# A change to a kernel

A Trainium2 kernel in Tile. Each change is traced through the code before it is run; then its result is given, and at the end why.

## The inputs

From the reference program:

~~~python
D_MODEL = 2048
BATCH = 1
SEQ = 256
DEPTH = 1
ATT_HEADS = 16
ATT_KV_HEADS = 2
HEAD_DIM = 64
ATT_WIDTH = ATT_HEADS * HEAD_DIM
KV_WIDTH = ATT_KV_HEADS * HEAD_DIM
GROUP = ATT_HEADS // ATT_KV_HEADS
WINDOW = 128
BLOCK = 128
ROT_DIM = HEAD_DIM // 4
ROPE_THETA = 500000.0
HG_HEADS = 8
HG_EXPAND = 128
HG_HEAD_V = 128
HG_F_WIDTH = HG_HEADS * HG_EXPAND
HG_V_WIDTH = HG_HEADS * HG_HEAD_V
CHUNK = 64
N_LB = DEPTH + 1
FFN_HIDDEN = ((8 * D_MODEL // 3 + 255) // 256) * 256
N_MOD = 6
IN_COLS = ATT_WIDTH + 2 * KV_WIDTH + 2 * HG_F_WIDTH + 2 * HG_V_WIDTH + 2 * D_MODEL
EPS = 1e-6
DEPTH_2 = 2
N_MIXERS = 2
GRID_W = 64
N_META = 16
NORM_EPS = 1e-6
ATTN_HEADS = 16
ATTN_KV_HEADS = 8
ATTN_GROUP = ATTN_HEADS // ATTN_KV_HEADS
ATTN_HEAD_DIM = 128
ATTN_WIDTH = ATTN_HEADS * ATTN_HEAD_DIM
ATTN_KV_WIDTH = ATTN_KV_HEADS * ATTN_HEAD_DIM
ATTN_IN = 2 * ATTN_WIDTH + 2 * ATTN_KV_WIDTH
Q_BLOCK = 128
ROPE_THETA_2 = 10000.0
ROPE_AXIS_DIM = ATTN_HEAD_DIM // 2
GLA_HEADS = 4
def setup_inputs(seed=0):
    out = dict(first_inputs(seed))
    for name, value in second_inputs(seed + 1).items():
        if name != "x":
            out[name + "_2"] = value
    return out
def setup_inputs(seed=0):
    import zlib
    import numpy as np
    out = dict(_drawn_inputs(seed))
    spreads = {}
    factors = {'hg_lower_bounds': 2.785,
     'attn_q_norm_2': 8.0,
     'attn_k_norm_2': 8.0,
     'gla_o_norm_2': 26.086,
     'post_norm_2': 2.746}
    for name, (base, spread) in spreads.items():
        noise = np.random.default_rng([zlib.crc32(name.encode()), seed]).standard_normal(out[name].shape)
        drawn = base * np.exp(spread * noise) if base else spread * noise
        out[name] = __import__('jax').numpy.asarray(drawn.astype(out[name].dtype))
    for name, factor in factors.items():
        out[name] = (out[name] * factor).astype(out[name].dtype)
    return out
~~~

## The kernel

This version passes the check below. Parts that the changes do not touch are left out, as marked.

~~~python
from contextlib import ExitStack
import concourse.bass as bass
import concourse.tile as tile
from concourse import mybir
from concourse._compat import with_exitstack
F32 = mybir.dt.float32
F32R = mybir.dt.float32r
I32 = mybir.dt.int32
U8 = mybir.dt.uint8
AF = mybir.ActivationFunctionType
ALU = mybir.AluOpType
AX = mybir.AxisListType
PSUM = bass.MemoryType.PSUM
D = 2048
S = 256
META = 16
T2 = S + META
KT = D // 128
HID = 5632
FGROUPS = [16, 16, 12]
CW = 1024
KG = [2, 2, 4, 4, 4]
G1 = 28
GF = 6
G2 = 6
TF = S + 2
LAG2 = 2
NSLOT = 22
NT1 = 13
NT2 = 4
NRAW = 5
NHOLD = 5
NSPLIT = 3
_VCOLS = {}
# ... lines 35 to 40 left out
NVEC = _n
_FCOLS = {}
# ... lines 43 to 47 left out
NFC = _n
NUC = 8 * 128 + 64
def _tile_chunks(ap, nk):
    kc = nk if nk <= 8 else nk // 2
    return [ap[:, k0 * 128:(k0 + kc) * 128] for k0 in range(0, nk, kc)]
# ... lines 53 to 76 left out
def body(ctx, tc, a, out, dbg=None):
    nc = tc.nc
    ctx.enter_context(tc.manual_schedule())
    cst = ctx.enter_context(tc.tile_pool(name="cst", bufs=1))
    wraw = ctx.enter_context(tc.tile_pool(name="wraw", bufs=NRAW))
    whp = ctx.enter_context(tc.tile_pool(name="whp", bufs=NSPLIT))
    wlp = ctx.enter_context(tc.tile_pool(name="wlp", bufs=NSPLIT))
    sm = ctx.enter_context(tc.tile_pool(name="sm", bufs=4))
    slp = ctx.enter_context(tc.tile_pool(name="slp", bufs=NSLOT))
    t1p = ctx.enter_context(tc.tile_pool(name="t1p", bufs=NT1))
    t2p = ctx.enter_context(tc.tile_pool(name="t2p", bufs=NT2))
    ps = ctx.enter_context(tc.tile_pool(name="ps", bufs=8, space=PSUM))
    def bank(name):
        return ps.tile([128, 512], F32, tag="b", name=name)
    def slot(name, dt=F32):
        return slp.tile([128, 4 * T2], dt, tag="s", name=name)
    def slot4(name, dt=F32):
        return slot(name, dt)[:, :4 * S].rearrange("p (a t) -> p a t", a=4)
    def tiles(name, n, T, dt=F32):
        sl = {}
        class Lazy:
            def __getitem__(self, i):
                if i // 4 not in sl:
                    sl[i // 4] = slot(f"{name}{i // 4}", dt)
                return sl[i // 4][:, (i % 4) * T:(i % 4 + 1) * T]
            def two(self, i):
                return sl[i // 4][:, (i % 4) * T:(i % 4 + 2) * T].rearrange(
                    "p (a t) -> p a t", a=2)
        return Lazy()
    def t1(name="t1", T=S):
        return t1p.tile([128, T2], F32, tag="t", name=name)[:, :T]
    def t2(name="t2", n=2, T=S):
        return t2p.tile([128, 2 * T2], F32, tag="t", name=name)[:, :n * T].rearrange(
            "p (a t) -> p a t", a=n)
    def small(name, n):
        return sm.tile([128, n], F32, tag=name, name=name)
    tt = nc.vector.tensor_tensor
    stt = nc.vector.scalar_tensor_tensor
    ts = nc.vector.tensor_scalar
    act = nc.scalar.activation
    def dump(name, ap):
        if dbg and name in dbg:
            nc.sync.dma_start(out=dbg[name], in_=ap)
    vec = cst.tile([128, NVEC], F32, name="vec")
    fc = cst.tile([128, NFC], F32, name="fc")
    uc = cst.tile([128, NUC], U8, name="uc")
    nc.scalar.dma_start(out=vec, in_=a["vec"])
    nc.scalar.dma_start(out=fc, in_=a["fc"])
    def load_x():
        xs = [slot("x") for _ in range(KT // 4)]
        for i, t in enumerate(xs):
            nc.sync.dma_start(out=t, in_=a["xt"][i])
        return [xs[k // 4][:, (k % 4) * T2:(k % 4 + 1) * T2] for k in range(KT)]
    x = load_x()
    def V(name, i=0, n=1):
        o, w = _VCOLS[name]
        return vec[:, o + i:o + i + n]
    def C(name, i=0, n=None):
        o, w = _FCOLS[name]
        n = w - i if n is None else n
        return fc[:, o + i:o + i + n]
    ident = C("ident")
    ones = C("ones")
    identr = cst.tile([128, 128], F32R, name="identr")
    maskr = cst.tile([128, 2 * 128], F32R, name="maskr")
    hh = [cst.tile([128, T2], F32R, name=f"hh{k}") for k in range(KT)]
    hl = [cst.tile([128, T2], F32R, name=f"hl{k}") for k in range(KT)]
    mod = cst.tile([128, 6 * KT], F32, name="mod")
    ada2 = cst.tile([128, 1], F32, name="ada2")
    gcol = cst.tile([128, 4, KT], F32, name="gcol")
    r2 = cst.tile([128, T2], F32, name="r2")
    plan = _plan(a)
    raws, splits = {}, {}
    ptr = dict(dma=0, hi=0, lo=0, use=0)
    def dma_chunks(upto):
        while ptr["dma"] < min(upto, len(plan)):
            i = ptr["dma"]
            n = plan[i].shape[1]
            raws[i] = wraw.tile([128, CW], F32, tag="raw", name="raw")
            nc.sync.dma_start(out=raws[i][:, :n], in_=plan[i])
            ptr["dma"] += 1
    def split_hi(upto):
        while ptr["hi"] < min(upto, len(plan)):
            i = ptr["hi"]
            n = plan[i].shape[1]
            dma_chunks(i + 1)
            wh = whp.tile([128, CW], F32R, tag="wh", name="wh")
            nc.scalar.copy(wh[:, :n], raws[i][:, :n])
            splits[i] = [wh, None]
            ptr["hi"] += 1
    def split_lo(upto):
        while ptr["lo"] < min(upto, len(plan)):
            i = ptr["lo"]
            n = plan[i].shape[1]
            split_hi(i + 1)
            wl = wlp.tile([128, CW], F32R, tag="wl", name="wl")
            tt(out=wl[:, :n], in0=raws.pop(i)[:, :n], in1=splits[i][0][:, :n].bitcast(F32),
               op=ALU.subtract)
            splits[i][1] = wl
            ptr["lo"] += 1
    def next_chunk():
        i = ptr["use"]
        ptr["use"] += 1
        split_lo(i + 1)
        split_hi(i + NSPLIT)
        return splits.pop(i)
    def later_chunks():
        i = ptr["use"]
        split_lo(i + NSPLIT - 1)
        split_hi(i + NSPLIT)
        dma_chunks(i + NSPLIT + 1)
    def mm3(o, wh, wl, xh, xl, first, last, skip=False):
        kw = dict(skip_group_check=True) if skip else {}
        nc.tensor.matmul(o, lhsT=wh, rhs=xh, start=first, stop=False, **kw)
        nc.tensor.matmul(o, lhsT=wh, rhs=xl, start=False, stop=False, **kw)
        nc.tensor.matmul(o, lhsT=wl, rhs=xh, start=False, stop=last, **kw)
    bg = []
    st_ = dict(credit=0.0, quota=0.0, rate=0.0)
    def spawn(gen, name=None):
        bg.append((name, gen))
    def advance(item):
        try:
            return next(item[1])
        except StopIteration:
            bg.remove(item)
            return 0.0
    def bg_step(budget, width=14):
        st_["credit"] = min(st_["credit"] + budget, 2.5)
        for item in list(bg)[:width]:
            if st_["credit"] <= 0:
                break
            st_["credit"] -= advance(item)
        st_["quota"] = min(st_["quota"] + st_["rate"], 4.0)
        if st_["quota"] >= 1.0:
            st_["quota"] -= 1.0
            st_["credit"] -= later_step()
    done = set()
    def until(*keys):
        while any(k not in done for k in keys):
            yield 0.0
    held = dict(n=0, most=NHOLD)
    def acquire(n):
        while held["n"] + n > held["most"]:
            yield 0.0
        held["n"] += n
    def release(n):
        held["n"] -= n
    def finish(*names):
        while any(n in names for n, _ in bg):
            bg_step(2.0, 8)
    def run(nk, hi, lo, T, evac, n):
        acc = bank("acc")
        kc = nk if nk <= 8 else nk // 2
        for k0 in range(0, nk, kc):
            wh, wl = next_chunk()
            for kk in range(kc):
                ks = slice(kk * 128, (kk + 1) * 128)
                k = k0 + kk
                mm3(acc[:, :T], wh[:, ks], wl[:, ks], hi(k), lo(k), k == 0, k == nk - 1)
            later_chunks()
            budget = kc * T * 3 / 2400.0 - kc * 128 / 960.0 - 0.07
            if k0 + kc == nk:
                budget -= evac(n, acc[:, :T]) or 0.0
            bg_step(budget)
    def rsqrt(v, r, t):
        ts(out=t.bitcast(I32), in0=v.bitcast(I32), scalar1=1, scalar2=None,
           op0=ALU.arith_shift_right)
        ts(out=r.bitcast(I32), in0=t.bitcast(I32), scalar1=-1, scalar2=0x5F3759DF,
           op0=ALU.mult, op1=ALU.add)
        for _ in range(3):
            stt(out=t, in0=r, scalar=-0.5, in1=v, op0=ALU.mult, op1=ALU.mult)
            tt(out=t, in0=t, in1=r, op=ALU.mult)
            stt(out=r, in0=t, scalar=1.5, in1=r, op0=ALU.add, op1=ALU.mult)
    def blocks(T):
        return [(o, min(128, T - o)) for o in range(0, T, 128)]
    def mean_eps(v, src, T, w, width):
        nf = T // 128 * w
        ts(out=v[:, :nf], in0=src[:, :nf], scalar1=1.0 / width, scalar2=1e-6, op0=ALU.mult,
           op1=ALU.add)
        m = T % 128
        if m:
            ts(out=v[:m, nf:nf + w], in0=src[:m, nf:nf + w], scalar1=1.0 / width, scalar2=1e-6,
               op0=ALU.mult, op1=ALU.add)
    def rstd_rows(acc, T, width):
        bl = blocks(T)
        n = len(bl)
        st = bank("st")
        v, r, w = small("rv", 4), small("rr", 4), small("rw", 4)
        for i, (o, m) in enumerate(bl):
            nc.tensor.matmul(st[:m, i:i + 1], lhsT=acc[:, o:o + m], rhs=ones[:, 0:1], start=True,
                             stop=True)
        if T % 128:
            nc.vector.memset(v, 1.0)
        mean_eps(v, st, T, 1, width)
        rsqrt(v[:, :n], r[:, :n], w[:, :n])
        dg = t2("dg", 3, 128)
        for i, (o, m) in enumerate(bl):
            ts(out=dg[:m, i, :m], in0=ident[:m, :m], scalar1=r[:m, i:i + 1], scalar2=None,
               op0=ALU.mult)
        yield 1.3
        rb = bank("rb")
        for i, (o, m) in enumerate(bl):
            nc.tensor.matmul(rb[:, o:o + m], lhsT=ones[:m, :], rhs=dg[:m, i, :m], start=True,
                             stop=True)
        return rb
    def now(gen):
        while True:
            try:
                next(gen)
            except StopIteration as e:
                return e.value
    def rstd_heads(ss, nh, T, back=True):
        bl = blocks(T)
        c = t1("rc", T)[:nh]
        nc.scalar.copy(c, ss[:nh, :T])
        yield 0.0
        qt = bank("qt")
        v, r, w = small("hv", 24), small("hr", 24), small("hw", 24)
        n = len(bl) * nh
        if T % 128:
            nc.vector.memset(v[:, :n], 1.0)
        for i, (o, m) in enumerate(bl):
            nc.tensor.transpose(qt[:m, i * nh:(i + 1) * nh], c[:, o:o + m], ident[:nh, :nh])
        mean_eps(v, qt, T, nh, 128)
        rsqrt(v[:, :n], r[:, :n], w[:, :n])
        yield 1.0
        if not back:
            return r
        bk = bank("rbk")
        for i, (o, m) in enumerate(bl):
            nc.tensor.transpose(bk[:nh, o:o + m], r[:m, i * nh:(i + 1) * nh], ident[:m, :m])
        c = t1("rc", T)[:nh]
        nc.scalar.copy(c, bk[:nh, :T])
        yield 0.0
        return c
    def pair(hi, lo, t, scale=None):
        if scale is None:
            nc.scalar.copy(hi, t)
        else:
            nc.scalar.mul(hi, t, scale)
        yield 0.0
        pair_lo(hi, lo, t, scale)
        yield 0.34
    def pair_lo(hi, lo, t, scale=None):
        if scale is None:
            tt(out=lo, in0=t, in1=hi.bitcast(F32), op=ALU.subtract)
        else:
            stt(out=lo, in0=t, scalar=scale, in1=hi.bitcast(F32), op0=ALU.mult, op1=ALU.subtract)
    ada_raw = []
    ada_todo = []
    def modv(s, j, n=1):
        return mod[:, s * KT + j:s * KT + j + n]
    def unit_first(j0, g):
        def view(t):
            return t[:, :2 * KT].rearrange("p (s j) -> p s j", s=2)[:, :, j0:j0 + g].rearrange(
                "p s (b q) -> p s b q", b=2)
        return dict(w=g * 64, view=view, j0=j0, g=g)
    def ada_take():
        return wraw.tile([128, CW], F32, tag="raw", name="araw")
    def ada_load(take=ada_take):
        if ada_todo:
            u, k = ada_todo.pop(0)
            raw = take()
            cs = slice(u["j0"] * 128, (u["j0"] + u["g"]) * 128)
            nc.sync.dma_start(out=raw[:, :4 * u["w"]].rearrange("p (s d) -> p s d", s=2),
                              in_=a["w_ada"][k][:, :, cs])
            ada_raw.append((u, k, raw))
    def ada_use():
        u, k, raw = ada_raw.pop(0)
        w = u["w"]
        if k == 0:
            u["bank"] = bank("ada")
        for i in range(4):
            nc.tensor.matmul(u["bank"][32 * i:32 * i + 32, :w],
                             lhsT=V("c", k).to_broadcast([128, 32]),
                             rhs=raw[:, i * w:(i + 1) * w], start=(k == 0), stop=(k == KT - 1),
                             skip_group_check=True)
        return u if k == KT - 1 else None
# ... lines 355 to 371 left out
    def later_load():
        if later_todo:
            s, j, half = later_todo.pop(0)
            raw = wraw.tile([128, CW], F32, tag="raw", name="araw")
            nc.sync.dma_start(out=raw, in_=a["w_adat"][(s - 2) * KT + j, :,
                                                       half * CW:(half + 1) * CW])
            later_raw.append((s, j, half, raw))
    def later_use():
        s, j, half, raw = later_raw.pop(0)
# ... lines 381 to 387 left out
        g = {2: (1, "gqm", 0.0), 4: (2, "gpf", 1.0), 5: (3, "gqf", 0.0)}.get(s)
        if g is not None:
            stt(out=gcol[:, g[0], j:j + 1], in0=m, scalar=g[2], in1=V(g[1], j), op0=ALU.add,
                op1=ALU.mult)
    def later_sets(*sets):
        if not cb:
            cb.extend(slot("cb")[:, :CW] for _ in range(2))
            for i in range(2):
                nc.sync.dma_start(
                    out=cb[i], in_=a["c"][i * CW:(i + 1) * CW].partition_broadcast(128))
        later_todo.extend((s, j, h) for s in sets for j in range(KT) for h in range(2))
    def later_step():
        cost = 0.0
        if later_raw:
            later_use()
            cost = 1.3
        later_load()
        return cost
    def later_finish():
        while later_todo or later_raw:
            later_step()
    def shift_columns():
        for j in range(KT):
            nc.scalar.copy(hh[j][:, S:TF], modv(3, j).to_broadcast([128, 2]))
        yield 0.0
        for j in range(KT):
            tt(out=hl[j][:, S:TF], in0=modv(3, j).to_broadcast([128, 2]),
               in1=hh[j][:, S:TF].bitcast(F32), op=ALU.subtract)
            if j % 4 == 3:
                yield 0.3
    R = slice(META, T2)
    P = [slot4(f"P{g}") for g in range(2)]
# ... lines 420 to 423 left out
    def to_tokens(t, dst, key=None):
        vt = bank("vt")
        for b in range(2):
            nc.tensor.transpose(vt[:, b * 128:(b + 1) * 128], t[:, b * 128:(b + 1) * 128], ident)
        nc.scalar.copy(dst, vt[:, :256].rearrange("p (b d) -> p b d", b=2))
        done.add(key)
        yield 0.0
    def first_place(n):
        if n >= 24:
            n -= 24
            return pair_of(qr, n), aq_pair(n)
        kind, g = ((0, 0), (0, 1), (1, 0), (2, 0), (1, 1), (2, 1))[n // 4]
        i = n % 4
        t = (P, qh, ih)[kind][g][:, i:i + 2]
        return t, (f_pair, q_pair, i_pair)[kind](g, i, t)
    def pair_of(tl, n):
        tl[n]
        return tl.two(n)
    def f_pair(g, i, t):
        yield 0.0
        act(out=t, in_=t, func=AF.Sigmoid)
        done.add(("f", g, i))
        yield 0.0
    def q_pair(g, i, t):
        yield 0.0
        th = t2("th")
        act(out=th, in_=t, func=AF.Tanh, scale=0.5)
        yield 0.0
        stt(out=t, in0=th, scalar=1.0, in1=t, op0=ALU.add, op1=ALU.mult)
        done.add(("q", g, i))
        yield 0.6
    def i_pair(g, i, t):
        yield 0.0
        if i == 0:
            vtok[g] = slot(f"vtok{g}")[:, :1024].rearrange("p (h b d) -> p h b d", h=4, b=2)
        yield from to_tokens(t[:, 0], vtok[g][:, i], None)
        yield from to_tokens(t[:, 1], vtok[g][:, i + 1], ("i", g, i))
    def aq_pair(n):
        yield 0.0
        yield from rope1(n, qr[n], qr[n])
        yield from rope1(n + 1, qr[n + 1], qr[n + 1])
    hgn2 = cst.tile([128, 1], F32, name="hgn2")
    gon2 = cst.tile([128, 4], F32, name="gon2")
    hpi = cst.tile([128, 1], F32, name="hpi")
    lbt = cst.tile([128, 5, 8], F32, name="lbt")
# ... lines 469 to 492 left out
    def angles():
# ... lines 494 to 509 left out
        act(out=cos1, in_=trn, func=AF.Sin, scale=-1.0, bias=hpi)
        done.add("angles")
        yield 0.0
    H1 = (lambda k: hh[k][:, :S]), (lambda k: hl[k][:, :S])
    def win(evac, n):
        run(KT, H1[0], H1[1], S, evac, n)
    ohh, ohl = tiles("ohh", 8, S, F32R), tiles("ohl", 8, S, F32R)
    oah, oal = tiles("oah", 8, S, F32R), tiles("oal", 8, S, F32R)
    def hgrn(g):
# ... lines 519 to 528 left out
        S0 = slot("S0")[:, :1024].rearrange("p (h b t) -> p h b t", h=4, b=2)
        nc.gpsimd.memset(S0, 0.0)
        yield 0.8
        act(out=key, in_=Pg, func=AF.Copy, scale=-1.0, bias=1.0)
        act(out=Pg, in_=Pg, func=AF.Ln)
        dump(f"logf{g}", Pg)
        yield 0.0
        def scores(lhs, rhs):
            out_ = []
            for pr in range(2):
                sb = bank("hgs")
                for i in range(4):
                    hd, b = pr * 2 + i // 2, i % 2
                    sl = slice(b * 128, (b + 1) * 128)
                    nc.tensor.matmul(sb[:, i * 128:(i + 1) * 128], lhsT=lhs[:, hd, sl],
                                     rhs=rhs[:, hd, sl], start=True, stop=True)
                out_.append(sb)
            return out_
        def put(lev, banks):
            m = uc[:, lev * 128:(lev + 1) * 128].unsqueeze(1).to_broadcast([128, 4, 128])
            for pr, sb in enumerate(banks):
                nc.vector.copy_predicated(
                    S0[:, pr * 2:pr * 2 + 2].rearrange("p h b t -> p (h b) t"), m,
                    sb.rearrange("p (a t) -> p a t", a=4))
        pend = None
        for lev in range(8):
            h = 1 << lev
            n = 4 * S // (2 * h)
            spl = lambda t: t.rearrange("p a (n two h) -> p (a n) two h", two=2, h=h)
            Pv, qv, kv = spl(Pg), spl(q), spl(key)
            last = Pv[:, :, 0, h - 1:h].to_broadcast([128, n, h])
            if lev:
                pend = (lev - 1, scores(Rt, Rt))
            else:
                pend = (7, scores(key, q))
            Rt = slot4("R")
            Rv = spl(Rt)
            act(out=Rv[:, :, 1, :], in_=Pv[:, :, 1, :], func=AF.Exp)
            if lev:
                tt(out=Rv[:, :, 0, :], in0=last, in1=Pv[:, :, 0, :], op=ALU.subtract)
            yield 0.6
            if lev:
                act(out=Rv[:, :, 0, :], in_=Rv[:, :, 0, :], func=AF.Exp)
            else:
                nc.scalar.copy(Rv[:, :, 0, :], kv[:, :, 0, :])
            put(*pend)
            yield 1.2
            tt(out=Rv[:, :, 1, :], in0=Rv[:, :, 1, :], in1=qv[:, :, 1, :], op=ALU.mult)
            if lev:
                tt(out=Rv[:, :, 0, :], in0=Rv[:, :, 0, :], in1=kv[:, :, 0, :], op=ALU.mult)
            if lev < 7:
                tt(out=Pv[:, :, 1, :], in0=Pv[:, :, 1, :], in1=last, op=ALU.add)
            yield 1.8
        release(2)
        sb = bank("hgx")
        for i in range(4):
            nc.tensor.matmul(sb[:, i * 128:(i + 1) * 128], lhsT=Rt[:, i, 0:128],
                             rhs=Rt[:, i, 128:256], start=True, stop=True)
        SX = key.rearrange("p a t -> p (a t)")[:, :512].rearrange("p (h t) -> p h t", h=4)
        nc.scalar.copy(SX, sb.rearrange("p (h t) -> p h t", h=4))
        yield 0.0
        o_ = Pg
        for pr in range(2):
            ob = bank("oh")
            for i in range(2):
                hd = pr * 2 + i
                o = ob[:, i * S:(i + 1) * S]
                vt = vtok[g][:, hd]
                nc.tensor.matmul(o[:, 0:128], lhsT=vt[:, 0], rhs=S0[:, hd, 0], start=True,
                                 stop=True)
                nc.tensor.matmul(o[:, 128:256], lhsT=vt[:, 0], rhs=SX[:, hd], start=True,
                                 stop=False)
                nc.tensor.matmul(o[:, 128:256], lhsT=vt[:, 1], rhs=S0[:, hd, 1], start=False,
                                 stop=True)
            nc.scalar.mul(o_[:, pr * 2:pr * 2 + 2], ob.rearrange("p (h t) -> p h t", h=2), 0.5)
        sq = slot4("R")
        act(out=sq, in_=o_, func=AF.Square)
        dump(f"oh{g}", o_)
        yield 0.0
        ss = bank("hgq")
        for i in range(4):
            nc.tensor.matmul(ss[:4, :S], lhsT=C("esel", 7 - i, 4), rhs=sq[:, i], start=(i == 0),
                             stop=(i == 3))
        hr = yield from rstd_heads(ss, 4, S)
        for i in range(4):
            rb = bank("hrb")
            nc.tensor.matmul(rb[:, :S], lhsT=ident[:4, i:i + 1].to_broadcast([4, 128]), rhs=hr,
                             start=True, stop=True)
            tt(out=o_[:, i], in0=rb[:, :S], in1=o_[:, i], op=ALU.mult)
            yield 0.34
        ohs[g] = o_
        done.add(("hgrn", g))
    ohs = {}
    def hg_gate(hd, t):
        while hd // 4 not in ohs:
            yield 0.0
        stt(out=t, in0=t, scalar=1.0, in1=ohs[hd // 4][:, hd % 4], op0=ALU.add, op1=ALU.mult)
        yield 0.34
        yield from pair(ohh[hd], ohl[hd], t, hgn2)
    def rope1(n, t, dst):
        yield from until("angles")
        pq = bank("pq")
        nc.tensor.matmul(pq[:, :S], lhsT=C("perm1"), rhs=t, start=True, stop=True)
        u = t1()
        tt(out=u, in0=pq[:, :S], in1=sin1, op=ALU.mult)
        tt(out=t, in0=t, in1=cos1, op=ALU.mult)
        tt(out=dst, in0=t, in1=u, op=ALU.add)
        done.add(("rope", n))
        yield 1.0
    def evac_rope1(n, p):
        t = t1()
        nc.scalar.copy(t, p)
        spawn(rope1(n, t, qr[n] if n < 8 else kr), "rope")
    def evac_av(n, p):
        t = t1()
        nc.scalar.copy(t, p)
        spawn(to_tokens(t, vat.rearrange("p (b d) -> p b d", b=2), "vat"), "rope")
    att = dict(live=0)
    def two(name, tb):
        if tb:
            return t2(name, 2, 256)
        return t1(name).rearrange("p (a t) -> p a t", a=2)
    def attend1(g, jq):
        yield from until("vat", ("rope", 8), ("rope", 2 * jq), ("rope", 2 * jq + 1))
        while att["live"] >= 2:
            yield 0.0
        att["live"] += 1
        yield from acquire(2)
        p0 = slice(64 * g, 64 * g + 64)
        sk = V("sink", g * 8 + jq * 2, 2)
        scs = []
        for tb in range(2):
            w = 128 * (tb + 1)
            sc = bank("asc")
            m = maskr[:, 256 - w:].unsqueeze(1).to_broadcast([128, 2, w])
            nc.tensor.matmul(sc[:, :2 * w].rearrange("p (i w) -> p i w", i=2), lhsT=identr, rhs=m,
                             start=True, stop=False)
            for i in range(2):
                nc.tensor.matmul(sc[:, i * w:(i + 1) * w],
                                 lhsT=qr[jq * 2 + i][p0, tb * 128:(tb + 1) * 128],
                                 rhs=kr[p0, 0:w], start=False, stop=(i == 1))
            scs.append(sc[:, :2 * w].rearrange("p (i w) -> p i w", i=2))
        mx = small("mx", 24).rearrange("p (b i c) -> p b i c", b=2, i=2)
        for tb in range(2):
            nc.vector.tensor_reduce(out=mx[:, tb, :, 0], in_=scs[tb], axis=AX.X, op=ALU.max)
        for tb in range(2):
            stt(out=mx[:, tb, :, 1], in0=mx[:, tb, :, 0], scalar=0.125, in1=sk, op0=ALU.mult,
                op1=ALU.max)
        for tb in range(2):
            tt(out=mx[:, tb, :, 3], in0=sk, in1=mx[:, tb, :, 1], op=ALU.subtract)
        ts(out=mx[:, :, :, 2], in0=mx[:, :, :, 1], scalar1=-1.0, scalar2=None, op0=ALU.mult)
        yield 1.5
        act(out=mx[:, :, :, 3], in_=mx[:, :, :, 3], func=AF.Exp)
        pr = []
        for tb in range(2):
            sv = two("s", tb)
            for i in range(2):
                act(out=sv[:, i], in_=scs[tb][:, i], func=AF.Exp, scale=0.125,
                    bias=mx[:, tb, i, 2:3], accum_out=mx[:, tb, i, 4:5])
            pr.append(sv)
        release(2)
        yield 0.0
        tt(out=mx[:, :, :, 4], in0=mx[:, :, :, 4], in1=mx[:, :, :, 3], op=ALU.add)
        nc.vector.reciprocal(out=mx[:, :, :, 5], in_=mx[:, :, :, 4])
        yield 0.3
        for tb in range(2):
            for i in range(2):
                nc.scalar.mul(pr[tb][:, i], pr[tb][:, i], mx[:, tb, i, 5:6])
        yield 0.0
        pT = []
        for tb in range(2):
            w = 128 * (tb + 1)
            tp = bank("atp")
            for i in range(2):
                for b in range(tb + 1):
                    c0 = i * w + b * 128
                    nc.tensor.transpose(tp[:, c0:c0 + 128], pr[tb][:, i, b * 128:(b + 1) * 128],
                                        ident)
            pt = two("pt", tb)
            nc.scalar.copy(pt, tp[:, :2 * w].rearrange("p (i w) -> p i w", i=2))
            pT.append(pt)
        yield 0.0
        ob = bank("ao")
        for i in range(2):
            nc.tensor.matmul(ob[p0, i * S:i * S + 128], lhsT=vat[:, p0], rhs=pT[0][:, i],
                             start=True, stop=True)
            for b in range(2):
                nc.tensor.matmul(ob[p0, i * S + 128:i * S + 256],
                                 lhsT=vat[:, b * 128 + p0.start:b * 128 + p0.stop],
                                 rhs=pT[1][:, i, b * 128:(b + 1) * 128], start=(b == 0),
                                 stop=(b == 1))
        for i in range(2):
            nc.scalar.copy(oah[jq * 2 + i][p0], ob[p0, i * S:(i + 1) * S])
        yield 0.0
        for i in range(2):
            pair_lo(oah[jq * 2 + i][p0], oal[jq * 2 + i][p0], ob[p0, i * S:(i + 1) * S])
        att["live"] -= 1
        yield 0.7
    def evac_gh(n, p):
        t = t1("gh")
        act(out=t, in_=p, func=AF.Tanh, scale=0.5)
        spawn(hg_gate(n, t), "hg")
    st = bank("st")
    for k in range(KT):
        sq = t1()
        act(out=sq, in_=x[k][:, R], func=AF.Square)
        nc.tensor.matmul(st[:, :S], lhsT=ones, rhs=sq, start=(k == 0), stop=(k == KT - 1))
    rbs, v, w = t1("rbs"), t1("rv"), t1("rw")
    ts(out=v, in0=st[:, :S], scalar1=1.0 / D, scalar2=1e-6, op0=ALU.mult, op1=ALU.add)
    rsqrt(v, rbs, w)
    units = [unit_first(sum(KG[:i]), g) for i, g in enumerate(KG)]
    ada_todo += [(u, k) for u in units for k in range(KT)]
    take = lambda: slot("araw")[:, :CW]
    def first_h(k):
        hf = hfs[k] = t1("hf")
        stt(out=hf, in0=x[k][:, R], scalar=gcol[:, 0, k:k + 1], in1=rbs, op0=ALU.mult,
            op1=ALU.mult)
        act(out=hh[k][:, :S], in_=hf, func=AF.Identity, bias=modv(0, k))
    def first_lo(k):
        stt(out=hl[k][:, :S], in0=hfs.pop(k), scalar=modv(0, k), in1=hh[k][:, :S].bitcast(F32),
            op0=ALU.add, op1=ALU.subtract)
    hfs = {}
    for _ in range(6):
        ada_load(take)
    for k in range(KT):
        u = ada_use()
        if k < KT - 6:
            ada_load(take)
        else:
            dma_chunks(min(k - KT + 7, 4))
    now(ada_columns(u))
    for _ in range(4):
        ada_load(take)
    for k in range(KG[0]):
        first_h(k)
    for k in range(KG[0]):
        first_lo(k)
    k0 = 0
    for gi, g in enumerate(KG):
        m = 8 // g
        nch = G1 // m
        steps, fin = 0, None
        last = gi == len(KG) - 1
        for c in range(nch):
            wh, wl = next_chunk()
            banks = []
            for i in range(m):
                if i % 2 == 0:
                    banks.append(bank("acc"))
                o = banks[-1][:, i % 2 * S:(i % 2 + 1) * S]
                for kk in range(g):
                    ks = slice((i * g + kk) * 128, (i * g + kk + 1) * 128)
                    mm3(o, wh[:, ks], wl[:, ks], hh[k0 + kk][:, :S], hl[k0 + kk][:, :S],
                        kk == 0 and i % 2 == 0, kk == g - 1, skip=True)
            if c == nch - 2 and not last:
                next(fin)
                for k in range(k0 + g, k0 + g + KG[gi + 1]):
                    first_h(k)
            if c == nch - 1 and not last:
                for k in range(k0 + g, k0 + g + KG[gi + 1]):
                    first_lo(k)
            later_chunks()
            for i, p in enumerate(banks):
                dst, then = first_place(c * m + i * 2)
                p = p.rearrange("p (a t) -> p a t", a=2)
                if gi == 0:
                    nc.scalar.copy(dst, p)
                else:
                    tt(out=dst, in0=p, in1=dst, op=ALU.add)
                if last:
                    spawn(then, "first")
            while not last and steps < min(KT, -(-KT * (c + 1) // (nch - 2))):
                u = ada_use()
                ada_load(take)
                steps += 1
                if u:
                    fin = ada_columns(u)
                    next(fin)
            if last:
                bg_step(0.8)
                if c == 8:
                    spawn(hgrn(0), "hg")
            if gi == 2:
                if c == 0:
                    later_constants()
                if c == 1:
                    spawn(angles(), "ang")
                bg_step(0.8)
        k0 += g
    later_sets(2, 4, 3)
    st_["rate"] = 0.65
    spawn(hgrn(1), "hg")
    for n in range(G1 - 24, 9):
        win(evac_rope1, n)
    win(evac_av, 0)
    for g in range(2):
        for jq in range(4):
            spawn(attend1(g, jq), "att")
    gat = tiles("gat", 2 * KT, S)
    def evac_gate(n, p):
        act(out=gat[n], in_=p, func=AF.Tanh, scale=0.5)
    def proj(n):
        y2 = []
        for oph, opl in ((oah, oal), (ohh, ohl)):
            wh, wl = next_chunk()
            yb = bank("yp")
            for k in range(8):
                ks = slice(k * 128, (k + 1) * 128)
                mm3(yb[:, :S], wh[:, ks], wl[:, ks], oph[k], opl[k], k == 0, k == 7)
            y2.append(yb[:, :S])
            later_chunks()
            if len(y2) == 1:
                ta = t1()
                stt(out=ta, in0=gat[2 * n], scalar=1.0, in1=y2[0], op0=ALU.add, op1=ALU.mult)
                bg_step(1.0)
            else:
                tb = t1()
                stt(out=tb, in0=gat[2 * n + 1], scalar=1.0, in1=y2[1], op0=ALU.add, op1=ALU.mult)
                tt(out=ta, in0=ta, in1=tb, op=ALU.add)
                spawn(pair(H1[0](n), H1[1](n), ta, 0.5), "pair")
                bg_step(0.7)
    for n in range(28):
        win(evac_gate, n)
    for n in range(8):
        while n // 4 not in ohs:
            bg_step(2.0)
        win(evac_gh, n)
    for n in range(28, 32):
        win(evac_gate, n)
    finish("hg", "att", "rope")
    x[:] = load_x()
    for n in range(KT):
        proj(n)
    dump("oah", oah[3].bitcast(F32))
    dump("ohh", ohh[3].bitcast(F32))
    dump("mgh", hh[3][:, :S].bitcast(F32))
    def add_sq(acc, sq, n):
        if n == 0:
            nc.vector.tensor_copy(acc, sq)
        else:
            tt(out=acc, in0=acc, in1=sq, op=ALU.add)
        yield 0.34
    def evac_y(y, acc, T):
        def evac(n, p):
            nc.scalar.copy(y[n], p)
            sq = t1("sq", T)
            act(out=sq, in_=p, func=AF.Square)
            spawn(add_sq(acc, sq, n), "y")
        return evac
    def residual(rb, y, T, col, k):
        t0 = T2 - T
        t = t1("u", T)
        tt(out=t, in0=rb[:, :T], in1=y[k], op=ALU.mult)
        stt(out=x[k][:, t0:], in0=t, scalar=col, in1=x[k][:, t0:], op0=ALU.mult, op1=ALU.add)
    def next_layer(y, yacc, Ty, ycol, Tx, xcol, G, T, evac):
        rb = now(rstd_rows(yacc, Ty, D))
        st = bank("xst")
        accs = [bank("wave") for _ in range(G)]
        t0 = T2 - Tx
        def begin(k):
            if k >= KT:
                return
            residual(rb, y, Ty, ycol(k), k)
            nc.scalar.mul(hh[k][:, :Tx], x[k][:, t0:], xcol(k))
            sqs[k] = t1("sq", Tx)
            act(out=sqs[k], in_=x[k][:, t0:], func=AF.Square)
        def begin_lo(k):
            if k < KT:
                pair_lo(hh[k][:, :Tx], hl[k][:, :Tx], x[k][:, t0:], xcol(k))
        sqs = {}
        begin(0)
        begin(1)
        begin_lo(0)
        for k in range(KT):
            wh, wl = next_chunk()
            for g in range(G):
                ks = slice(g * 128, (g + 1) * 128)
                mm3(accs[g][:, :T], wh[:, ks], wl[:, ks], hh[k][:, :T], hl[k][:, :T], k == 0,
                    k == KT - 1)
            nc.tensor.matmul(st[:, :Tx], lhsT=ones, rhs=sqs.pop(k), start=(k == 0),
                             stop=(k == KT - 1))
            begin_lo(k + 1)
            later_chunks()
            begin(k + 2)
        v, w = t1("xv", Tx), t1("xw", Tx)
        ts(out=v, in0=st[:, :Tx], scalar1=1.0 / D, scalar2=1e-6, op0=ALU.mult, op1=ALU.add)
        rsqrt(v, r2[:, :Tx], w)
        for g in range(G):
            evac(g, accs[g][:, :T])
    finish("pair")
    y, yacc = tiles("y", KT, S), t1("yacc")
    for n in range(KT):
        run(KT, H1[0], H1[1], S, evac_y(y, yacc, S), n)
    later_finish()
    spawn(shift_columns(), "y")
    finish("y")
    ffc = cst.tile([128, 88], F32, name="ffc")
    ffs = {}
    zz = {}
    def evac_ff(n, p):
        j, up = n // 2, n % 2
        cc = ffc[:, n:n + 1]
        nc.vector.tensor_copy(cc, p[:, S:S + 1])
        t = t1("t")
        tt(out=t, in0=p[:, :S], in1=r2[:, :S], op=ALU.mult)
        spawn(ff_up(j, t, cc, zz["h"], zz["l"]) if up else ff_gate(j, t, cc), "ff")
        return 0.45
    def ff_gate(j, t, cc):
        m = t1("m")
        act(out=m, in_=t, func=AF.Sigmoid, bias=cc)
        yield 0.0
        stt(out=m, in0=t, scalar=cc, in1=m, op0=ALU.add, op1=ALU.mult)
        ffs[j] = m
        yield 0.34
    def ff_up(j, t, cc, zh, zl):
        while j not in ffs:
            yield 0.0
        stt(out=t, in0=t, scalar=cc, in1=ffs.pop(j), op0=ALU.add, op1=ALU.mult)
        yield 0.34
        yield from pair(zh[j], zl[j], t)
    H2 = (lambda k: hh[k][:, :TF]), (lambda k: hl[k][:, :TF])
    y2, yacc2 = tiles("y", KT, S), t1("yacc")
    def evac_part(gi):
        def evac(n, p):
            if gi == 0:
                nc.scalar.copy(y2[n], p)
            else:
                tt(out=y2[n], in0=p, in1=y2[n], op=ALU.add)
            if gi == len(FGROUPS) - 1:
                spawn(y2_sq(n), "y")
            return 0.34 * min(gi, 1)
        return evac
    def y2_sq(n):
        sq = t1("sq")
        act(out=sq, in_=y2[n], func=AF.Square)
        yield 0.0
        yield from add_sq(yacc2, sq, n)
    for gi, gn in enumerate(FGROUPS):
        zz["h"], zz["l"] = tiles("zh", gn, S, F32R), tiles("zl", gn, S, F32R)
        n0 = 0
        if gi == 0:
            next_layer(y, yacc, S, lambda k: gcol[:, 1, k:k + 1], S,
                       lambda k: gcol[:, 2, k:k + 1], GF, TF, evac_ff)
            dump("x1", x[5])
            later_sets(5)
            st_["rate"] = 0.2
            n0 = GF
        for n in range(n0, 2 * gn):
            run(KT, H2[0], H2[1], TF, evac_ff, n)
        finish("ff")
        zh, zl = zz["h"], zz["l"]
        for n in range(KT):
            run(gn, lambda k: zh[k], lambda k: zl[k], S, evac_part(gi), n)
    later_finish()
    finish("y")
    T = T2
    tbs = blocks(T)
    HA = (lambda k: hh[k]), (lambda k: hl[k])
# ... lines 987 to 991 left out
    def scaled(name, p, r=slice(0, T2)):
        t = t1(name, p.shape[1])
        tt(out=t, in0=p, in1=r2[:, r], op=ALU.mult)
        return t
    def rope2(t, dst):
        pq = bank("pq2")
        nc.tensor.matmul(pq[:, :T], lhsT=C("perm2"), rhs=t, start=True, stop=True)
        u = t1("ru", T)
        tt(out=u, in0=pq[:, :T], in1=C("sin2"), op=ALU.mult)
        tt(out=t, in0=t, in1=C("cos2"), op=ALU.mult)
        tt(out=dst, in0=t, in1=u, op=ALU.add)
# ... lines 1003 to 1024 left out
    def evac_k2(n, p):
        t = scaled("rt", p)
        spawn(key_head(n, t), "kv")
        return 0.35
    def value_head(n, t):
        vt = bank("vt")
        for b, (o, m) in enumerate(tbs):
            nc.tensor.transpose(vt[:m, b * 128:(b + 1) * 128], t[:, o:o + m], ident)
        for b, (o, m) in enumerate(tbs):
            nc.scalar.copy(vt2[b][:m, n, :], vt[:m, b * 128:(b + 1) * 128])
        yield 0.0
    def evac_v2(n, p):
        spawn(value_head(n, scaled("rt", p)), "kv")
        return 0.35
# ... lines 1039 to 1095 left out
    def evac_q2(n, p):
        spawn(query_head(n, scaled("rt", p)), "at")
        return 0.35
    oph, opl = tiles("oph", 16, T, F32R), tiles("opl", 16, T, F32R)
    def evac_g2(n, p):
        spawn(gate_head(n, scaled("g", p)), "gate")
        return 0.35
    def gate_head(n, g):
        t = t1("gt", T)
        act(out=t, in_=g, func=AF.Tanh, scale=0.5)
        yield 0.0
        stt(out=t, in0=t, scalar=1.0, in1=g, op0=ALU.add, op1=ALU.mult)
        yield 0.35
        while n not in oo:
            yield 0.0
        tt(out=t, in0=t, in1=oo.pop(n), op=ALU.mult)
        yield 0.35
        yield from pair(oph[n], opl[n], t, 0.5)
# ... lines 1114 to 1119 left out
    def evac_seq(i, p):
        f, n = seq[i]
        return f(n, p)
    next_layer(y2, yacc2, S, lambda k: gcol[:, 3, k:k + 1], T, lambda k: V("pre", k), G2, T,
               evac_seq)
    dump("x2", x[5])
    for i in range(G2, len(seq)):
        if i == 16:
            finish("kv")
# ... lines 1129 to 1132 left out
    for n in range(KT):
        run(KT, lambda k: oph[k], lambda k: opl[k], T, evac_y(y, yacc, T), n)
    finish("y")
    HR = (lambda k: hh[k][:, R]), (lambda k: hl[k][:, R])
# ... lines 1137 to 1140 left out
    gph, gpl = tiles("gph", 16, S, F32R), tiles("gpl", 16, S, F32R)
    fl = lambda t: t.rearrange("p a t -> p (a t)")
    Ns, qks, SSs, vbs, gouts = {}, {}, {}, {}, {}
    def gla_gates(hd):
        if hd:
            yield from until(("gates", hd - 1))
        N = slot("N").rearrange("p (a t) -> p a t", a=4)
        E = slot("E").rearrange("p (a t) -> p a t", a=4)
# ... lines 1149 to 1165 left out
        Ns[hd] = N
        done.add(("gates", hd))
        yield 1.2
    def gla_scores(hd):
        while hd not in Ns:
            yield 0.0
        N = Ns.pop(hd)
# ... lines 1173 to 1219 left out
        for h in (64, 128):
            nb = S // (2 * h)
            halves = lambda t: t.rearrange("p a (n two h) -> p a n two h", two=2, h=h)
            v, gv, qv, kv = (halves(t) for t in (N[:, :, R], graw, q, kx[:, :, R]))
            tl = tot[:, :, 0:nb]
# ... lines 1225 to 1227 left out
            LU = slot("LU")[:, :1024].rearrange("p (a t) -> p a t", a=8)
            L, U = LU[:, 0:4], LU[:, 4:8]
# ... lines 1230 to 1269 left out
        SS = slot("SS")[:, :3 * S].rearrange("p (a t) -> p a t", a=3)
# ... lines 1271 to 1300 left out
    def gla_out(hd):
        while hd not in SSs:
            yield 0.0
        SS, (vv, vM) = SSs.pop(hd), vbs.pop(hd)
# ... lines 1305 to 1323 left out
    def evac_lr(_, p):
        tt(out=lr, in0=p, in1=r2, op=ALU.mult)
        for hd in range(4):
            spawn(gla_gates(hd), "gates")
        return 0.35
# ... lines 1329 to 1343 left out
    def evac_gv(i, p):
        hd, n = divmod(i, 4)
        spawn(gla_value(hd, n, scaled("vt", p)), f"go{hd}")
        if n == 3:
            spawn(gla_out(hd), f"go{hd}")
        return 0.35
    def evac_go(n, p):
        spawn(gla_gate(n, scaled("g", p, R)), "gate")
        return 0.35
    def gla_gate(n, g):
        t = t1("gt")
        act(out=t, in_=g, func=AF.Tanh, scale=0.5)
        yield 0.0
        stt(out=t, in0=t, scalar=1.0, in1=g, op0=ALU.add, op1=ALU.mult)
        yield 0.34
        while n // 4 not in gouts:
            yield 0.0
        tt(out=t, in0=t, in1=gouts[n // 4][:, n % 4], op=ALU.mult)
        yield 0.34
        yield from pair(gph[n], gpl[n], t, gon2[:, n % 4:n % 4 + 1])
    seq3 = [(evac_lr, 0, False)]
    for hd in range(5):
# ... lines 1366 to 1368 left out
        if hd >= 1:
            seq3 += [(evac_go, (hd - 1) * 4 + n, True) for n in range(4)]
    next_layer(y, yacc, T, lambda k: V("post", k), T, lambda k: V("pre", KT + k), G2, T,
               lambda i, p: seq3[i][0](seq3[i][1], p))
    dump("x3", x[5])
    for i in range(G2, len(seq3)):
        f, n, real = seq3[i]
        h = HR if real else HA
# ... lines 1377 to 1379 left out
    for n in range(KT):
        run(KT, lambda k: gph[k], lambda k: gpl[k], S, evac_y(y, yacc, S), n)
    finish("y")
    rb = now(rstd_rows(yacc, S, D))
# ... lines 1384 to 1386 left out
def _pack(np, w, cols):
    K = w.shape[0]
    kt = K // 128
    v = w.reshape(kt, 128, w.shape[1])
    out = np.zeros((len(cols), 128, kt, 128), w.dtype)
    for i, c in enumerate(cols):
        for dst, src, n in c:
            out[i, :, :, dst:dst + n] = v[:, :, src:src + n].transpose(1, 0, 2)
    return out.reshape(len(cols), 128, kt * 128)
def _wave(np, w, cols):
    kt, g = w.shape[0] // 128, len(cols)
    return _pack(np, w, cols).reshape(g, 128, kt, 128).transpose(2, 1, 0, 3).reshape(
        kt, 128, g * 128)
def _full(start, n):
    return [[(0, start + i * 128, 128)] for i in range(n)]
def _layout(inp):
# ... lines 1403 to 1457 left out
    a["gk_up"] = f["gla_gk_up_2"][0]
    col = lambda t: np.asarray(t).reshape(-1, 128).T
    parts = dict(c=col(f["c"][0]), bada=col(f["b_ada"][0]), gpm=col(f["g_pre_mix"][0]),
                 gqm=col(f["g_post_mix"][0]), gpf=col(f["g_pre_ffn"][0]),
                 gqf=col(f["g_post_ffn"][0]), hglb=col(f["hg_lower_bounds"]),
# ... lines 1463 to 1492 left out
    sidx, tidx = p[:, None], p[None, :]
    fcs = dict(ident=np.eye(128, dtype=f32), ones=np.ones((128, 128), f32), perm1=perm1,
               perm2=perm2, cos2=np.cos(angs.astype(np.float64)).astype(f32),
               sin2=np.sin(angs.astype(np.float64)).astype(f32),
# ... lines 1497 to 1503 left out
        same = (sidx // (2 * h)) == (tidx // (2 * h))
# ... lines 1505 to 1509 left out
def kernel(**inputs):
# ... lines 1511 to 1516 left out
    aps = {n: nc.dram_tensor(f"in_{n}", v.shape, _mybir.dt.from_np(v.dtype),
                             kind="ExternalInput").ap() for n, v in arrays.items()}
    out = nc.dram_tensor("out_t", (D, S), F32, kind="ExternalOutput").ap()
# ... lines 1520 to 1524 left out
~~~

## The check

Each version is built for the chip and then run in the instruction-level simulator with its race detector on. The run must end, and the outputs must be finite and agree with the reference within bounds. A version can fail by a data race, a semaphore race, a deadlock, NaN or inf, wrong values, a read of memory that it has not written, or a refusal by the build. The simulator fills memory that was never written with NaN and refuses most reads of bytes that still belong to an earlier tile. Tile gives a tile its slot at its first write; tiles of one tag take their slots in the order in which the code first writes them, while other ready work may be reordered; a deadlock over slots is found when the kernel is built.

## Change 1, to the kernel above

~~~diff
--- before.py
+++ after.py
@@ -816,7 +816,7 @@
                 bg_step(0.8)
         k0 += g
     later_sets(2, 4, 3)
-    st_["rate"] = 0.65
+    st_["rate"] = 0.4
     spawn(hgrn(1), "hg")
     for n in range(G1 - 24, 9):
         win(evac_rope1, n)
@@ -856,6 +856,7 @@
     for n in range(28, 32):
         win(evac_gate, n)
     finish("hg", "att", "rope")
+    st_["rate"] = 0.85
     x[:] = load_x()
     for n in range(KT):
         proj(n)
~~~

### Trace

1. Hunks in order.
   - Hunk 1: `st_["rate"] = 0.4` replaces 0.65 after `later_sets(2, 4, 3)`. It sets how often `bg_step` calls `later_step` (pool `wraw`, tag "raw", and the two `cb` slots).
   - Hunk 2: `st_["rate"] = 0.85` after `finish("hg", "att", "rope")`. It applies to the 16 `proj` calls and the y loop. No shape, index or operand changes. The interleaving of the `pair` generators changes, and with it the lifetimes of `t1p` tiles (tag "t", NT1 = 13).

2. Hunk 1, work count. `later_sets(2, 4, 3)` queues 3 × 16 × 2 = 96 loads. The wins are 5 + 1 + 28 + 8 + 4 = 46, two `bg_step` calls each: 92 × 0.4 ≈ 37 steps, plus a few in the `finish` and `ohs` waits. Some 45 to 60 loads therefore remain when `proj` starts. Question: can a modulation column be read before it is made? Sets 2, 4 and 3 are read in `shift_columns` and in the `next_layer` after it, and `later_finish()` stands before both and drains `later_todo` and `later_raw`. The suspicion closes there. The body of `later_use` is partly left out.

3. Hunk 1, credit. Fewer steps at cost 1.3 leave more credit for hgrn and attention, so their tiles are released sooner. `acquire`, `att["live"]` and `until` still bound them, and `finish("hg", "att", "rope")` drains them.

4. Hunk 2, `later_step` supply. At most 32 × 0.85 ≈ 27 steps run in `proj`, fewer than remain. `later_raw` is refilled by each `later_load()`, so every such step costs 1.3.

5. Hunk 2, credit balance. One `proj` adds 1.0 + 0.7 = 1.7. Two quota increments cost on average 2 × 0.85 × 1.3 = 2.21. The net is −0.51 before any pair is paid. At 0.65 the cost was 1.69, so the net was about +0.01 and the starting credit could carry roughly seven pairs of 0.34. Question: do the pairs starve now, and who holds tiles then?

6. Run by hand from the highest possible credit, 2.5, with quota 0.
   - n=0: A stays 2.5, quota 0.85, no step. p0 is spawned. B: p0 issues its hi copy, step, credit 1.2.
   - n=1: A 2.2, p0's lo costs 0.34, step, 0.56. B 1.26, p0 ends, p1 hi, step, −0.04.
   - n=2: A 0.96, p1 lo, step, −0.68. B 0.02, p1 ends, p2 hi, step, −1.28.
   - n=3: A −0.28, quota 0.95, no step. B 0.42, p2 lo gives 0.08, p3 hi, step, −1.22.
   - n=4: A −0.22, the loop breaks, step, −1.52. B −0.82, step, −2.12.
   - n=5 ends at −3.02. At n=6 the one skipped step leaves −2.62, n=7 A peaks at −1.62, then it sinks again.

   From n=4 on, `if st_["credit"] <= 0: break` stops every pair. The drift is negative and a skipped step comes only about once in 6.7 calls, so no later trip becomes positive.

7. Tiles. `ta = t1()` is read by `pair` twice, by `nc.scalar.copy/mul` and by `pair_lo` after a yield. So `ta` stays live until the lo instruction is issued. p0, p1 and p2 are read out; p3 onwards are not. In `proj(n)` the live tiles are n − 3 pending `ta`, plus the new `ta` and `tb`. At n=14 that is 11 + 2 = 13, exactly NT1. At n=15 it is 12 + 2 = 14.

8. Does another line free one in time? The pending reads are issued only in later `bg_step` calls or in `finish("pair")`, which follows the last `proj`. In `proj(15)` the write of `tb` comes before its own second `bg_step`, so the vector `stt` waits for a slot whose last reader, `pair_lo`, is behind it in program order on the same engine. The Trainium skill states that VectorE's queue is strict FIFO, and `tc.manual_schedule()` keeps each engine's instructions in the order written, so the later instruction cannot overtake. The wait is circular.

9. Other starting points. With quota 0.3 and credit 2.5, the first two calls both step (1.2, 0.6), n=1 A skips, and p2's lo is again the last one issued, at n=3 A. p3 onwards are pending, so the count is the same 14. A lower starting credit, likely after `finish` spends some, fills the 13 slots earlier. Any other `t1` tile still live in left-out lines would only worsen it.

10. Remaining places. The y loop and `later_finish` run at 0.85 too, but come after the blockage. No new operand or memory access appears, and `later_finish()` still stands before the reads of the modulation columns (step 2), so a race or uninitialised read from this diff is not likely.

11. Forecast: the modulation columns stay ordered by `later_finish()`, but the starved `pair` generators leave 14 live tiles for the 13 slots of `t1p` by the last `proj`. A slot deadlock found at build is the expected first failure; the margin is a tile or so, which leaves some doubt.

Verdict before the run: it deadlocks (chance of passing: 13 in 100).

### Result

The version deadlocked.

~~~text
DeadlockException: Deadlock detected!
Tile t1_7911 (needed by I-7912, InstTensorScalarPtr from kernel.py::846) is waiting for a slot of tag 't' of pool 't1p' (bufs=13); all of that tag's slots are held by t1_6990, t1_7062, t1_7137, t1_7212, t1_7284, t1_7359, t1_7434, t1_7509, t1_7579, t1_7654, t1_7729, t1_7801, t1_7875.
Tile araw_7923 (needed by I-7924, InstDMACopy from kernel.py::376) is waiting for a slot of tag 'raw' of pool 'wraw' (bufs=5); all of that tag's slots are held by araw_7878, araw_7916, araw_7919, raw_7873, raw_7909.
If the tiles on a line above must be live at the same time, raise bufs= for their tag or give some of them another tag.
  line 1521, in kernel: with _tile.TileContext(nc) as tc:
~~~

## Trying a fix

Steps 7 and 8 found this fault: line 846 is the write of `tb` (`t1_7911`), and the thirteen holders match twelve pending `ta` tiles plus the current one. A repair can bound pending pairs without undoing either rate. The blocked `araw_7923` is likely a consequence.

~~~diff
--- before.py
+++ after.py
@@ -829,4 +829,6 @@
         act(out=gat[n], in_=p, func=AF.Tanh, scale=0.5)
     def proj(n):
+        while sum(m == "pair" for m, _ in bg) > 4:
+            bg_step(2.0)
         y2 = []
         for oph, opl in ((oah, oal), (ohh, ohl)):
~~~

At most four pairs enter a `proj`, so with `ta` and `tb` six tiles of NT1 = 13 are live. Each added call gains 2.0 against about 1.1 for modulation, so the loop ends. The y loop earns 2.84 per column against 2.21 plus 0.34 and should not starve. Extra `later_step` calls may come sooner, each using a tile before loading the next. Left-out lines of `later_use` remain a small risk. Chance of passing: 88 in 100.

The patched version passed the check.

The run confirms the forecast: with at most four pairs entering a `proj`, the build no longer stops and the check passes; the patched version was not run on a chip. The patch cures the fault for the check and keeps both rates. It gives up some pacing: each extra `bg_step(2.0)` also adds 0.85 to the quota, so `proj` may run more modulation steps than two calls would. The y loop needed no mending; its income per column is nearer 2.85 than 2.84.

## Why change 1 failed

By the section on the check, a deadlock over slots is found when the kernel is built. A write that needs a slot cannot wait for reads that are themselves held behind it, as the pending `pair_lo` calls were here. At 0.65 two calls cost 1.69 against an income of 1.7, so modulation alone did not sink the credit, and the starting credit paid for enough `pair_lo` calls; nothing in `proj` itself bounded the pending pairs.

On a chip. The build stops while the instructions are being ordered, so no program exists and nothing reaches a chip.

The trace in hindsight. The forecast was right, with the right cause; steps 5 to 8 decided it. Recounted, the table of steps 6 and 7 holds. Step 10 is wrong that `later_finish` runs at 0.85: it calls `later_step()` in a loop and reads no rate; nothing rests on that. Step 9 overstates that a lower starting credit fills the slots earlier: with quota 0 the cap of 2.5 gives the same table for any start from 0.8 up. The spacing of the ids in the message fits that table, and araw_7916, araw_7919 and araw_7923 follow each other too closely to hold another 24 matmuls, so the fill likely came in the last `proj`, just before `finish("pair")`. Step 8 also cited VectorE's FIFO, a rule of the running engine; what the message shows is the build's slot wait. The 1.3 per step is printed in `later_step`, so the left-out part of `later_use` was not needed. Step 2's count of remaining loads is an estimate.

To carry over. When a change alters the rate of background work charged to a shared credit, add up income and cost per loop trip; if the net is negative, count the tiles of each tag held by the generators it stops against that tag's `bufs`.
